# A change to a kernel

A Trainium2 kernel in Tile. Each change is traced through the code before it is run; then its result is given, and at the end why.

## The inputs

From the reference program:

~~~python
D_MODEL = 1024
BATCH = 1
SEQ = 512
DEPTH = 1
CHUNK = 64
Q_BLOCK = 128
D_A = D_MODEL // 2
N_A = 64
H_A = D_A // N_A
LORA_W = max(32, int(round(1.8 * D_A ** 0.5 / 32)) * 32)
LORA_A = max(32, int(round(1.8 * D_A ** 0.5 / 32)) * 32)
LORA_G = max(32, int(round(0.6 * D_A ** 0.8 / 32)) * 32)
LNX_EPS = 64e-5
D_B = D_MODEL // 2
HD_B = 64
H_B = D_B // HD_B
D_FF = ((8 * D_MODEL // 3 + 255) // 256) * 256
RMS_EPS = 1e-6
SHIFT_COLS = 3 * D_A + LORA_W + LORA_A + LORA_G
FOX_COLS = 3 * D_B + H_B
IN_COLS = SHIFT_COLS + FOX_COLS + 2 * D_MODEL
kernel_name = "rwkv7_fox_gated_macaron_block"
_drawn_inputs = setup_inputs
def setup_inputs(seed: int = 0) -> dict:
    key = jax.random.key(seed)
    ks = jax.random.split(key, 28)
    L = DEPTH
    f32 = jnp.float32
    def nrm(k, shape, scale):
        return jax.random.normal(k, shape, f32) * scale
    def gain(k, shape):
        return 1.0 + 0.05 * jax.random.normal(k, shape, f32)
    return {
        "x": nrm(ks[0], (BATCH, SEQ, D_MODEL), 1.0),
        "ffn1_norm": gain(ks[1], (L, D_MODEL)),
        "ffn1_w1": nrm(ks[2], (L, D_MODEL, D_FF), D_MODEL ** -0.5),
        "ffn1_w3": nrm(ks[3], (L, D_MODEL, D_FF), D_MODEL ** -0.5),
        "ffn1_w2": nrm(ks[4], (L, D_FF, D_MODEL), D_FF ** -0.5),
        "mix_norm": gain(ks[5], (L, D_MODEL)),
        "w_in": nrm(ks[6], (L, D_MODEL, IN_COLS), D_MODEL ** -0.5),
        "shift_mu": jax.random.uniform(ks[7], (L, SHIFT_COLS), f32),
        "rwkv_w0": jax.random.uniform(ks[8], (L, D_A), f32, -6.5, -1.5),
        "rwkv_w_up": nrm(ks[9], (L, LORA_W, D_A), 0.5 * LORA_W ** -0.5),
        "rwkv_a0": nrm(ks[10], (L, D_A), 0.1),
        "rwkv_a_up": nrm(ks[11], (L, LORA_A, D_A), LORA_A ** -0.5),
        "rwkv_g_up": nrm(ks[12], (L, LORA_G, D_A), LORA_G ** -0.5),
        "rwkv_k_k": 0.85 + 0.05 * jax.random.normal(ks[13], (L, D_A), f32),
        "rwkv_k_a": gain(ks[14], (L, D_A)),
        "rwkv_r_k": nrm(ks[15], (L, H_A, N_A), 0.1),
        "rwkv_lnx_g": gain(ks[16], (L, D_A)),
        "rwkv_lnx_b": nrm(ks[17], (L, D_A), 0.02),
        "rwkv_proj": nrm(ks[18], (L, D_A, D_MODEL), D_A ** -0.5),
        "fox_f_bias": 2.0 + 0.5 * jax.random.normal(ks[19], (L, H_B), f32),
        "fox_q_norm": gain(ks[20], (L, HD_B)),
        "fox_k_norm": gain(ks[21], (L, HD_B)),
        "fox_proj": nrm(ks[22], (L, D_B, D_MODEL), D_B ** -0.5),
        "w_out": nrm(ks[23], (L, D_MODEL, D_MODEL), D_MODEL ** -0.5),
        "ffn2_norm": gain(ks[24], (L, D_MODEL)),
        "ffn2_w1": nrm(ks[25], (L, D_MODEL, D_FF), D_MODEL ** -0.5),
        "ffn2_w3": nrm(ks[26], (L, D_MODEL, D_FF), D_MODEL ** -0.5),
        "ffn2_w2": nrm(ks[27], (L, D_FF, D_MODEL), D_FF ** -0.5),
        "final_norm": gain(jax.random.fold_in(key, 99), (D_MODEL,)),
    }
def setup_inputs(seed=0):
    import zlib
    import numpy as np
    out = dict(_drawn_inputs(seed))
    spreads = {}
    factors = {'rwkv_w_up': 8.0,
     'rwkv_a0': 5.371,
     'rwkv_k_k': 4.188,
     'rwkv_k_a': 3.855,
     'rwkv_lnx_g': 4.191,
     'rwkv_lnx_b': 8.0,
     'fox_q_norm': 7.86,
     'fox_k_norm': 8.0,
     'ffn2_norm': 3.047}
    for name, (base, spread) in spreads.items():
        noise = np.random.default_rng([zlib.crc32(name.encode()), seed]).standard_normal(out[name].shape)
        drawn = base * np.exp(spread * noise) if base else spread * noise
        out[name] = __import__('jax').numpy.asarray(drawn.astype(out[name].dtype))
    for name, factor in factors.items():
        out[name] = (out[name] * factor).astype(out[name].dtype)
    return out
~~~

## The kernel

This version passes the check below. Parts that the changes do not touch are left out, as marked.

~~~python
import math
from contextlib import ExitStack
import concourse.bass as bass
import concourse.tile as tile
from concourse import mybir
from concourse.masks import make_identity
from concourse._compat import with_exitstack
F32 = mybir.dt.float32
F32R = mybir.dt.float32r
BF16 = mybir.dt.bfloat16
AF = mybir.ActivationFunctionType
ALU = mybir.AluOpType
AX = mybir.AxisListType
PSUM = bass.MemoryType.PSUM
DRAM = bass.MemoryType.DRAM
P = 128
T = 512
D = 1024
KD = D // P
DFF = 2816
KF = DFF // P
DA = 512
NP = DA // P
C = 32
NC = T // C
NB = T // P
RMS_EPS = 1e-6
LNX_EPS = 64e-5
DEC = math.exp(-0.5)
PAR_FFN1, PAR_MIX, PAR_FFN2, PAR_MU = 0, 8, 16, 24
PAR_MUA, PAR_MUG = 36, 37
PAR_W0, PAR_A0, PAR_KK, PAR_KA, PAR_RK, PAR_LG, PAR_LB = 38, 42, 46, 50, 54, 58, 62
PAR_Q, PAR_K, PAR_F = 66, 67, 68
PAR_N = 69
COL_W = 3 * DA
COL_G = COL_W + 64
COL_Q = COL_W + 160
COL_KF = COL_Q + 512
COL_VF = COL_KF + 512
COL_F = COL_VF + 512
COL_GA = COL_F + 8
COL_GB = COL_GA + D
# ... lines 43 to 48 left out
    w_out, ffn2_norm, ffn2_w1, ffn2_w3, ffn2_w2, final_norm, out, dbg=None,
):
    nc = tc.nc
    dve, act, pool, pe = nc.vector, nc.scalar, nc.gpsimd, nc.tensor
    cp = ctx.enter_context(tc.tile_pool(name="cp", bufs=1))
    xp = ctx.enter_context(tc.tile_pool(name="xp", bufs=1))
    wp = ctx.enter_context(tc.tile_pool(name="wp", bufs=2))
    tp = ctx.enter_context(tc.tile_pool(name="tp", bufs=4))
    pm = ctx.enter_context(tc.tile_pool(name="pm", bufs=3, space=PSUM))
    pr = ctx.enter_context(tc.tile_pool(name="pr", bufs=3, space=PSUM))
    pf = ctx.enter_context(tc.tile_pool(name="pf", bufs=2, space=PSUM))
    dp = ctx.enter_context(tc.tile_pool(name="dp", bufs=1, space=DRAM))
    def dump(name, ap):
        if dbg is not None and name in dbg:
            nc.gpsimd.dma_start(dbg[name], ap)
    def bank(name, pool_=None):
        pool_ = pool_ or pm
        return pool_.tile([P, T], F32, tag="b", name=name)
    def tmp(name, shape=(P, T), dt=F32, tag="t", **kw):
        return tp.tile(list(shape), dt, tag=tag, name=name, **kw)
    ident = cp.tile([P, P], F32, name="ident")
    make_identity(nc, ident)
    identb = cp.tile([P, P], BF16, name="identb")
    dve.tensor_copy(identb[:], ident[:])
    ones = cp.tile([P, P], F32, name="ones")
    dve.memset(ones[:], 1.0)
    bones = cp.tile([P, P], F32, name="bones")
# ... lines 76 to 90 stand in the diff
        for j, strict in ((0, ALU.is_gt), (1, ALU.is_ge)):
            v = gmask[b * 32:(b + 1) * 32, j, :]
            pool.affine_select(out=v, in_=v, compare_op=strict, fill=0.0, base=0,
                               pattern=[[1, C]], channel_multiplier=-1)
    dmask = cp.tile([P, P], BF16, name="dmask")
    pool.memset(dmask[:], 0.0)
    pool.affine_select(out=dmask[:], in_=dmask[:], compare_op=ALU.is_ge, fill=-1e30, base=0,
                       pattern=[[-1, P]], channel_multiplier=1)
    sel = cp.tile([72, 8, P], BF16, name="sel")
    pool.memset(sel[:], 0.0)
    for b in range(3):
# ... lines 102 to 137 stand in the diff
            nc.sync.dma_start(raw[:, :, c0:c0 + src.shape[1]],
                              src.rearrange("(k p) c -> p k c", p=P))
        hi = wp.tile([P, kt, n], F32R, tag="whi", name="whi")
        lo = wp.tile([P, kt, n], F32R, tag="wlo", name="wlo")
        act.copy(hi[:], raw[:])
        dve.tensor_tensor(lo[:], raw[:], hi[:].bitcast(F32), op=ALU.subtract)
        return hi, lo
    def mm3(ps, whi, wlo, xhi, xlo, first, last):
# ... lines 146 to 151 stand in the diff
        else:
            dve.tensor_copy(dst_hi, src)
        dve.tensor_tensor(dst_lo, src, dst_hi.bitcast(F32), op=ALU.subtract)
    xctx = ExitStack()
    rtp = xctx.enter_context(tc.tile_pool(name="xr1", bufs=1, side="right"))
    xT = [rtp.tile([P, T], F32, name=f"xT{c}") for c in range(KD)]
# ... lines 158 to 164 stand in the diff
            hi = xp.tile([P, T], F32R, tag=f"xh{c}", name=f"xh{c}")
            lo = xp.tile([P, T], F32R, tag=f"xl{c}", name=f"xl{c}")
            dve.tensor_scalar(hi[:], xT[c][:], g, None, op0=ALU.mult)
# ... lines 168 to 173 stand in the diff
                act.activation(sq[:], xT[c][:], AF.Square)
                pool.tensor_tensor(s.acc[:], s.acc[:], sq[:], op=ALU.add)
            s.hi[c], s.lo[c] = hi, lo
            s.n += 1
        def finish(s):
# ... lines 179 to 203 stand in the diff
                c0 = j * P
                w1h, w1l = load_w([(0, w1[0][:, c0:c0 + P])], KD, P)
                w3h, w3l = load_w([(0, w3[0][:, c0:c0 + P])], KD, P)
                pa = bank("pa")
# ... lines 208 to 213 stand in the diff
                act.activation(sa[:], a[:], AF.Silu)
                b = tmp("fb")
                dve.tensor_tensor(b[:], pb[:], nrm.rstd[:], op=ALU.mult)
                h = tmp("fh")
                dve.tensor_tensor(h[:], b[:], sa[:], op=ALU.mult)
                hi = hp.tile([P, T], F32R, name=f"hh{j}")
                lo = hp.tile([P, T], F32R, name=f"hl{j}")
                split(hi[:], lo[:], h[:], "dve")
                hh.append(hi)
                hl.append(lo)
            for m in range(KD):
                ps = bank("pd")
                for k0, kn in ((0, 8), (8, 8), (16, 6)):
                    wh, wl = load_w([(0, w2[0][k0 * P:(k0 + kn) * P, m * P:(m + 1) * P])], kn, P)
                    for k in range(kn):
                        kk = k0 + k
                        mm3(ps[:], wh[:, k, :], wl[:, k, :], hh[kk][:], hl[kk][:], kk == 0, kk == KF - 1)
                dve.scalar_tensor_tensor(xT[m][:], ps[:], 0.5, xT[m][:], op0=ALU.mult, op1=ALU.add)
                nxt(m)
    mix = Norm(PAR_MIX)
    xsave = dp.tile([KD, P, T], F32, name="xsave")
# ... lines 235 to 242 stand in the diff
    W = w_in[0]
    def win(c0, n=P):
        return [(0, W[:, c0:c0 + n])]
    nrm2 = Norm(PAR_FFN2)
    with ExitStack() as mx:
        rp = mx.enter_context(tc.tile_pool(name="rp", bufs=1))
        sctx = ExitStack()
        sp = sctx.enter_context(tc.tile_pool(name="sp", bufs=1))
# ... lines 251 to 271 stand in the diff
        mix.cols(ps[0:96, :], wh, wl, 96)
# ... lines 273 to 316 stand in the diff
            act.activation(rn[:], rn[:], AF.Ln)
            act.activation(rn[:], rn[:], AF.Exp, scale=-0.5)
            dve.tensor_tensor(kk[:], kk[:], rn[:], op=ALU.mult)
            t = tmp("kt")
            dve.tensor_scalar(t[:], a[:], -1.0, pc(PAR_KA + p), op0=ALU.add, op1=ALU.mult)
            dve.scalar_tensor_tensor(k[:], t[:], 1.0, k[:], op0=ALU.add, op1=ALU.mult)
            ka = tmp("kka")
            pool.tensor_tensor(ka[:], kk[:], a[:], op=ALU.mult)
            BK = t2.tile([P, NC, 2, C], F32, name="BK", tag="BK", bufs=2)
            dve.tensor_tensor(BK[:, :, 0, :], ch(ka), ch(Pi), op=ALU.mult)
            dve.tensor_tensor(BK[:, :, 1, :], ch(k), ch(Pi), op=ALU.mult)
            for q in range(2):
# ... lines 329 to 345 stand in the diff
                for q in range(2):
                    s = slice(q * 64, (q + 1) * 64)
                    o = slice((1 - q) * 64, (2 - q) * 64)
                    for c in range(8):
                        cc = g * 8 + c
                        pe.matmul(gp[o, c], BK[s, cc], G[p][q][s, cc], start=True, stop=True)
                for q in range(2):
                    o = slice((1 - q) * 64, (2 - q) * 64)
                    dve.tensor_tensor(
                        G[p][q][o, g * 8:(g + 1) * 8].rearrange("p c a t -> p c (a t)"),
                        gp[o].rearrange("p c a t -> p c (a t)"),
                        gmask[o].rearrange("p a t -> p (a t)").unsqueeze(1).broadcast_to([64, 8, 2 * C]),
                        op=ALU.mult)
            for q in range(2):
                r0 = (1 - q) * 64
# ... lines 361 to 369 stand in the diff
        for t in range(1, C):
            pv = Tall[:, C * C:C * C + t * t].rearrange("p (a b) -> p a b", b=t)
# ... lines 372 to 442 stand in the diff
        nf = tmp("nf", (72, T))
        act.activation(nf[FR, :], fz[FR, :], AF.Abs)
# ... lines 445 to 453 stand in the diff
        dve.tensor_tensor(nf[FR, :], fz[FR, :], cst[0:8, :], op=ALU.subtract)
# ... lines 455 to 474 stand in the diff
        rtok = rp.tile([P, NB], F32, name="rtok")
        dve.tensor_copy(rtok[:], rtk[:, 0:NB])
        vw = [load_w([(0, W[k0 * P:(k0 + 2) * P, COL_VF:COL_VF + 512])], 2, 512) for k0 in range(0, KD, 2)]
        vt = []
        vps = [bank(f"pv{b}", q_) for b, q_ in zip(range(NB), (pm, pm, pf, pf))]
        for kg, (wh, wl) in enumerate(vw):
            for b in range(NB):
                bs = slice(b * P, (b + 1) * P)
                for k in range(2):
                    kk = kg * 2 + k
                    mm3(vps[b][:], mix.hi[kk][:, bs], mix.lo[kk][:, bs], wh[:, k, :], wl[:, k, :],
                        kk == 0, kk == KD - 1)
        for b in range(NB):
# ... lines 488 to 501 stand in the diff
                    bs = slice(b * P, n)
                    lp = pf.tile([P, T], F32, tag="b", name="lp")
# ... lines 504 to 596 stand in the diff
    with tc.tile_pool(name="fin", bufs=1) as fp:
        fg = fp.tile([P, D], F32, name="fg")
        nc.gpsimd.dma_start(fg[:], final_norm.unsqueeze(0).broadcast_to([P, D]))
        for b in range(NB):
            bs = slice(b * P, (b + 1) * P)
# ... lines 602 to 608 left out
            for g in range(2):
                sq = tmp("osq")
# ... lines 611 to 620 left out
def kernel(**inputs):
# ... lines 622 to 626 left out
    for name in _INS:
        a = np.ascontiguousarray(inputs[name])
        arrays[f"in_{name}_dram"] = a
        args.append(nc.dram_tensor(f"in_{name}_dram", a.shape, mybir.dt.from_np(a.dtype), kind="ExternalInput").ap())
# ... lines 631 to 635 left out
~~~

## The check

Each version is built for the chip and then run in the instruction-level simulator with its race detector on. The run must end, and the outputs must be finite and agree with the reference within bounds. A version can fail by a data race, a semaphore race, a deadlock, NaN or inf, wrong values, a read of memory that it has not written, or a refusal by the build. The simulator fills memory that was never written with NaN and refuses most reads of bytes that still belong to an earlier tile. Tile gives a tile its slot at its first write; tiles of one tag take their slots in the order in which the code first writes them, while other ready work may be reordered; a deadlock over slots is found when the kernel is built.

## Change 1, to the kernel above

~~~diff
--- before.py
+++ after.py
@@ -76,15 +76,14 @@
     dve.memset(bones[:], 0.0)
     dve.memset(bones[0:64, 0:64], 1.0)
     dve.memset(bones[64:128, 64:128], 1.0)
+    bonesr = cp.tile([P, P], F32R, name="bonesr")
+    dve.tensor_copy(bonesr[:], bones[:])
     epsr = cp.tile([P, 1], F32, name="epsr")
     dve.memset(epsr[:], RMS_EPS)
     epsl = cp.tile([P, 1], F32, name="epsl")
     dve.memset(epsl[:], LNX_EPS)
     onec = cp.tile([P, 1], F32, name="onec")
     dve.memset(onec[:], 1.0)
-    cmask = cp.tile([P, T], F32, name="cmask")
-    pool.memset(cmask[:], 1.0)
-    pool.memset(cmask[:].rearrange("p (c t) -> p c t", t=C)[:, :, 0:1], 0.0)
     gmask = cp.tile([P, 2, C], F32, name="gmask")
     pool.memset(gmask[:], 1.0)
     for b in range(4):
@@ -102,36 +101,6 @@
         v = sel[b * 32:b * 32 + 8]
         pool.affine_select(out=v, in_=v, compare_op=ALU.not_equal, fill=1.0, base=0,
                            pattern=[[-1, 8], [0, P]], channel_multiplier=1)
-    rows = cp.tile([PAR_N, P], F32, name="rows")
-    pool.memset(rows[:], 0.0)
-    def par_rows(r, n, ap, w=P):
-        nc.gpsimd.dma_start(rows[r:r + n, 0:w], ap.rearrange("(a b) -> a b", b=w))
-    par_rows(PAR_FFN1, 8, ffn1_norm[0])
-    par_rows(PAR_MIX, 8, mix_norm[0])
-    par_rows(PAR_FFN2, 8, ffn2_norm[0])
-    par_rows(PAR_MU, 12, shift_mu[0, 0:COL_W])
-    par_rows(PAR_MUA, 1, shift_mu[0, COL_W:COL_G], 64)
-    par_rows(PAR_MUG, 1, shift_mu[0, COL_G:COL_Q], 96)
-    for r, ap in ((PAR_W0, rwkv_w0), (PAR_A0, rwkv_a0), (PAR_KK, rwkv_k_k), (PAR_KA, rwkv_k_a),
-                  (PAR_LG, rwkv_lnx_g), (PAR_LB, rwkv_lnx_b)):
-        par_rows(r, 4, ap[0])
-    nc.gpsimd.dma_start(rows[PAR_RK:PAR_RK + 4, :], rwkv_r_k[0].rearrange("(a h) n -> a (h n)", h=2))
-    for r, ap in ((PAR_Q, fox_q_norm), (PAR_K, fox_k_norm)):
-        for h in range(2):
-            nc.gpsimd.dma_start(rows[r:r + 1, h * 64:(h + 1) * 64], ap)
-    nc.gpsimd.dma_start(rows[PAR_F:PAR_F + 1, 64:72], fox_f_bias)
-    par = cp.tile([P, PAR_N], F32, name="par")
-    ptp = bank("ptp")
-    pe.transpose(ptp[:, 0:PAR_N], rows[:], ident[0:PAR_N, 0:PAR_N])
-    dve.tensor_copy(par[:], ptp[:, 0:PAR_N])
-    dve.tensor_scalar(par[:, PAR_Q:PAR_Q + 1], par[:, PAR_Q:PAR_Q + 1], 0.125, None, op0=ALU.mult)
-    def pc(i):
-        return par[:, i:i + 1]
-    loraw = cp.tile([P, DA], F32, name="loraw")
-    nc.gpsimd.dma_start(loraw[0:32, :], rwkv_w_up[0])
-    nc.gpsimd.dma_start(loraw[32:64, :], rwkv_a_up[0])
-    gup = cp.tile([96, DA], F32, name="gup")
-    nc.gpsimd.dma_start(gup[:], rwkv_g_up[0])
     def load_w(aps, kt, n):
         raw = wp.tile([P, kt, n], F32, tag="raw", name="raw", bufs=3)
         for c0, src in aps:
@@ -146,6 +115,16 @@
         pe.matmul(ps, whi, xhi, start=first, stop=False)
         pe.matmul(ps, whi, xlo, start=False, stop=False)
         pe.matmul(ps, wlo, xhi, start=False, stop=last)
+    def ln_act(out, in_, **kw):
+        pre = act.preload_act_table_set("natural_log_exp_and_others")
+        tc.keep_in_program_order(pre)
+        tc.keep_in_program_order(act.activation(out, in_, AF.Ln, **kw))
+    def headsum(ps, src):
+        hi, lo = tmp("shi", dt=F32R), tmp("slo", dt=F32R)
+        dve.tensor_copy(hi[:], src)
+        dve.tensor_tensor(lo[:], src, hi[:].bitcast(F32), op=ALU.subtract)
+        pe.matmul(ps, bonesr[:], hi[:], start=True, stop=False)
+        pe.matmul(ps, bonesr[:], lo[:], start=False, stop=True)
     def split(dst_hi, dst_lo, src, hi_eng="act"):
         if hi_eng == "act":
             act.copy(dst_hi, src)
@@ -158,7 +137,7 @@
     class Norm:
         def __init__(s, gain):
             s.hi, s.lo, s.gain, s.n = [None] * KD, [None] * KD, gain, 0
-            s.acc = xp.tile([P, T], F32, tag="acc", name="acc")
+            s.acc = None
             s.rstd = None
         def add(s, c):
             g = pc(s.gain + c)
@@ -168,6 +147,7 @@
             dve.scalar_tensor_tensor(lo[:], xT[c][:], g, hi[:].bitcast(F32),
                                      op0=ALU.mult, op1=ALU.subtract)
             if s.n == 0:
+                s.acc = xp.tile([P, T], F32, tag="acc", name="acc", bufs=2)
                 act.activation(s.acc[:], xT[c][:], AF.Square)
             else:
                 sq = tmp("sq")
@@ -179,25 +159,60 @@
             ps = bank("ssum")
             pe.matmul(ps[:], ones[:], s.acc[:], start=True, stop=True)
             ln = tmp("rln")
-            act.activation(ln[:], ps[:], AF.Ln, bias=epsr[:, 0:1], scale=1.0 / D)
+            ln_act(ln[:], ps[:], bias=epsr[:, 0:1], scale=1.0 / D)
             s.rstd = xp.tile([P, T], F32, tag="rstd", name="rstd")
             act.activation(s.rstd[:], ln[:], AF.Exp, scale=-0.5)
         def cols(s, ps, whi, wlo, m):
             for k in range(KD):
                 mm3(ps, whi[:, k, 0:m], wlo[:, k, 0:m], s.hi[k][:], s.lo[k][:], k == 0, k == KD - 1)
+    par = cp.tile([P, PAR_N], F32, name="par")
+    def pc(i):
+        return par[:, i:i + 1]
+    g1 = rtp.tile([8, P], F32, name="g1")
+    nc.scalar.dma_start(g1[:], ffn1_norm[0].rearrange("(a b) -> a b", b=P))
+    gtp = bank("gtp")
+    pe.transpose(gtp[:, 0:8], g1[:], ident[0:8, 0:8])
+    dve.tensor_copy(par[:, 0:8], gtp[:, 0:8])
     nrm = Norm(PAR_FFN1)
     with tc.tile_pool(name="x0", bufs=1) as x0:
-        xin = x0.tile([P, NB, D], F32, name="xin")
-        for b in range(NB):
-            nc.sync.dma_start(xin[:, b, :], x[0, b * P:(b + 1) * P, :])
+        xin = [x0.tile([P, NB, D // 4], F32, name=f"xin{g}") for g in range(4)]
+        for g in range(4):
+            nc.sync.dma_start(xin[g][:], x[0, :, g * 256:(g + 1) * 256].rearrange("(b p) c -> p b c", p=P))
         for c in range(KD):
             ps = bank("xtp")
             for b in range(NB):
-                pe.transpose(ps[:, b * P:(b + 1) * P], xin[:, b, c * P:(c + 1) * P], ident[:])
+                pe.transpose(ps[:, b * P:(b + 1) * P], xin[c // 2][:, b, (c % 2) * P:(c % 2 + 1) * P], ident[:])
             act.copy(xT[c][:], ps[:])
             nrm.add(c)
-    nrm.finish()
-    def ffn(nrm, w1, w3, w2, nxt):
+    rows = rtp.tile([PAR_N, P], F32, name="rows")
+    loraw = cp.tile([P, DA], F32, name="loraw")
+    gup = cp.tile([96, DA], F32, name="gup")
+    pool.memset(rows[:], 0.0)
+    def load_params():
+        def par_rows(r, n, ap, w=P):
+            nc.sync.dma_start(rows[r:r + n, 0:w], ap.rearrange("(a b) -> a b", b=w))
+        par_rows(PAR_MIX, 8, mix_norm[0])
+        par_rows(PAR_FFN2, 8, ffn2_norm[0])
+        par_rows(PAR_MU, 12, shift_mu[0, 0:COL_W])
+        par_rows(PAR_MUA, 1, shift_mu[0, COL_W:COL_G], 64)
+        par_rows(PAR_MUG, 1, shift_mu[0, COL_G:COL_Q], 96)
+        for r, ap in ((PAR_W0, rwkv_w0), (PAR_A0, rwkv_a0), (PAR_KK, rwkv_k_k), (PAR_KA, rwkv_k_a),
+                      (PAR_LG, rwkv_lnx_g), (PAR_LB, rwkv_lnx_b)):
+            par_rows(r, 4, ap[0])
+        nc.sync.dma_start(rows[PAR_RK:PAR_RK + 4, :], rwkv_r_k[0].rearrange("(a h) n -> a (h n)", h=2))
+        for r, ap in ((PAR_Q, fox_q_norm), (PAR_K, fox_k_norm)):
+            for h in range(2):
+                nc.sync.dma_start(rows[r:r + 1, h * 64:(h + 1) * 64], ap)
+        nc.sync.dma_start(rows[PAR_F:PAR_F + 1, 64:72], fox_f_bias)
+        nc.sync.dma_start(loraw[0:32, :], rwkv_w_up[0])
+        nc.sync.dma_start(loraw[32:64, :], rwkv_a_up[0])
+        nc.sync.dma_start(gup[:], rwkv_g_up[0])
+    def place_params():
+        ptp = bank("ptp")
+        pe.transpose(ptp[:, 0:PAR_N], rows[:], ident[0:PAR_N, 0:PAR_N])
+        dve.tensor_copy(par[:, 8:PAR_N], ptp[:, 8:PAR_N])
+        dve.tensor_scalar(par[:, PAR_Q:PAR_Q + 1], par[:, PAR_Q:PAR_Q + 1], 0.125, None, op0=ALU.mult)
+    def ffn(nrm, w1, w3, w2, nxt, during=()):
         with tc.tile_pool(name="hp", bufs=1) as hp:
             hh, hl = [], []
             for j in range(KF):
@@ -208,6 +223,10 @@
                 nrm.cols(pa[:], w1h, w1l, P)
                 pb = bank("pb")
                 nrm.cols(pb[:], w3h, w3l, P)
+                if j == 0:
+                    nrm.finish()
+                if j in during:
+                    during[j]()
                 a = tmp("fa")
                 dve.tensor_tensor(a[:], pa[:], nrm.rstd[:], op=ALU.mult)
                 sa = tmp("fs")
@@ -235,8 +254,7 @@
     def mix_add(c):
         nc.gpsimd.dma_start(xsave[c], xT[c][:])
         mix.add(c)
-    ffn(nrm, ffn1_w1, ffn1_w3, ffn1_w2, mix_add)
-    mix.finish()
+    ffn(nrm, ffn1_w1, ffn1_w3, ffn1_w2, mix_add, {2: load_params, 10: place_params})
     for c in range(KD):
         dump(f"x1_{c}", xT[c][:])
     xctx.close()
@@ -251,21 +269,25 @@
         pctx = ExitStack()
         t2 = pctx.enter_context(tc.tile_pool(name="t2", bufs=1, side="right"))
         def shifted(ps, rows, mu, name, pool_=None, extra=None):
-            u = tp.tile([P, T + 1], F32, tag="u", name="u", bufs=2)
+            u = t2.tile([P, T + 1], F32, tag="u", name="u", bufs=2)
             n = extra or rows
             dve.tensor_tensor(u[0:n, 1:T + 1], ps[0:n, :], mix.rstd[0:n, :], op=ALU.mult)
             pool.memset(u[0:rows, 0:1], 0.0)
             df = tmp("df")
             pool.tensor_tensor(df[0:rows, :], u[0:rows, 0:T], u[0:rows, 1:T + 1], op=ALU.subtract)
-            o = (pool_ or t2).tile([P, T], F32, name=name, tag=name)
+            if isinstance(pool_, bass.AP):
+                o = pool_
+            else:
+                o = pool_.tile([P, T], F32, name=name, tag=name)
             dve.scalar_tensor_tensor(o[0:rows, :], df[0:rows, :], pc(mu)[0:rows, :], u[0:rows, 1:T + 1],
                                      op0=ALU.mult, op1=ALU.add)
             return o, u
         wh, wl = load_w([(0, W[:, COL_W:COL_W + 64]), (64, W[:, COL_F:COL_F + 8])], KD, 72)
         ps = bank("pl")
         mix.cols(ps[0:72, :], wh, wl, 72)
-        la, u = shifted(ps, 64, PAR_MUA, "la", extra=72)
-        fz = rp.tile([72, T], F32, name="fz")
+        mix.finish()
+        la, u = shifted(ps, 64, PAR_MUA, "la", rp, extra=72)
+        fz = la
         dve.tensor_scalar(fz[64:72, :], u[64:72, 1:T + 1], pc(PAR_F)[64:72, :], None, op0=ALU.add)
         wh, wl = load_w(win(COL_G, 96), KD, 96)
         ps = bank("pl")
@@ -273,44 +295,64 @@
         lg, _ = shifted(ps, 96, PAR_MUG, "lg", rp)
         act.activation(la[0:32, :], la[0:32, :], AF.Tanh)
         act.activation(lg[0:96, :], lg[0:96, :], AF.Sigmoid)
+        cmask = t2.tile([P, T], F32, name="cmask")
+        pool.memset(cmask[:], 1.0)
+        pool.memset(cmask[:].rearrange("p (c t) -> p c t", t=C)[:, :, 0:1], 0.0)
         G = [[sp.tile([P, NC, 2, C], F32, name=f"G{p}{q}") for q in range(2)] for p in range(NP)]
         BKe = [sp.tile([P, NC, 2, C], F32, name=f"BKe{p}") for p in range(NP)]
         PC = rp.tile([P, NP, NC], F32, name="PC")
         Ld = dp.tile([P, C, C], F32, name="Ld")
         Td = dp.tile([P, C, C], F32, name="Td")
-        vs, bons = [], []
+        V4 = rp.tile([P, NP, T], F32, name="V4")
+        vs, bons = [V4[:, p] for p in range(NP)], []
         ch = lambda t: t[:].rearrange("p (c t) -> p c t", t=C)
+        RD = sp.tile([P, 8, NP, 2, 64], F32, name="RD")
+        Tall = sp.tile([P, 2 * C * C], F32, name="Tall")
+        alt = {n: RD[:, 6 + i].rearrange("p a b c -> p (a b c)") for i, n in enumerate(("k", "r"))}
+        alt["Pi"], alt["kk"] = Tall[:, 0:T], Tall[:, T:2 * T]
+        alt["Pp"] = Tall[:, 2 * T:2 * T + NC * (C + 1)]
+        def prep(name, p, n=T):
+            if p % 2:
+                return alt[name]
+            t = t2.tile([P, n], F32, name=name, tag=name)
+            return t[:]
+        zslots = [h for g in G[3] for h in (g[:, 0:8], g[:, 8:16])] + [BKe[3][:, 0:8], BKe[3][:, 8:16]]
+        zslots = [h.rearrange("p c a t -> p (c a t)") for h in zslots] + [RD[:, 4 + i].rearrange("p a b c -> p (a b c)") for i in range(2)]
+        za = []
+        for p in range(NP):
+            za.append((zslots[2 * p], zslots[2 * p + 1]))
+            for r0, par0, o in ((0, PAR_W0, zslots[2 * p]), (32, PAR_A0, zslots[2 * p + 1])):
+                ps = bank("pz", pf)
+                pe.matmul(ps[:], loraw[r0:r0 + 32, p * P:(p + 1) * P], la[r0:r0 + 32, :], start=True, stop=True)
+                sg = act.activation(o, ps[:], AF.Sigmoid, bias=pc(par0 + p))
         for p in range(NP):
             kps = bank("pk")
             mix.cols(kps[:], *load_w(win(DA + p * P), KD, P), P)
-            k, _ = shifted(kps, P, PAR_MU + 4 + p, "k")
+            k, _ = shifted(kps, P, PAR_MU + 4 + p, "k", prep("k", p))
             rps = bank("pk")
             mix.cols(rps[:], *load_w(win(p * P), KD, P), P)
-            r, _ = shifted(rps, P, PAR_MU + p, "r")
+            r, _ = shifted(rps, P, PAR_MU + p, "r", prep("r", p))
             vps = bank("pk")
             mix.cols(vps[:], *load_w(win(2 * DA + p * P), KD, P), P)
-            v, _ = shifted(vps, P, PAR_MU + 8 + p, f"v{p}", rp)
-            vs.append(v)
-            za = []
-            for r0, par0, nm in ((0, PAR_W0, "z"), (32, PAR_A0, "a")):
-                ps = bank("pz")
-                pe.matmul(ps[:], loraw[r0:r0 + 32, p * P:(p + 1) * P], la[r0:r0 + 32, :], start=True, stop=True)
-                o = t2.tile([P, T], F32, name=nm, tag=nm)
-                act.activation(o[:], ps[:], AF.Sigmoid, bias=pc(par0 + p))
-                za.append(o)
-            cz, a = za
+            v, _ = shifted(vps, P, PAR_MU + 8 + p, f"v{p}", vs[p])
+            cz, a = za[p]
             dve.tensor_tensor_scan(cz[:], cmask[:], cz[:], initial=0.0, op0=ALU.mult, op1=ALU.add)
-            Pp = t2.tile([P, NC, C + 1], F32, name="Pp", tag="Pp")
+            Pp = prep("Pp", p, NC * (C + 1)).rearrange("p (c t) -> p c t", t=C + 1)
             pool.memset(Pp[:, :, 0:1], 1.0)
-            act.activation(Pp[:, :, 1:C + 1], ch(cz), AF.Exp, scale=-DEC)
-            Pi = t2.tile([P, T], F32, name="Pi", tag="Pi")
+            if p == 0:
+                with tc.issue_after(sg.ins):
+                    pre = act.preload_act_table_set("natural_log_exp_and_others")
+            ex = act.activation(Pp[:, :, 1:C + 1], ch(cz), AF.Exp, scale=-DEC)
+            if p == 0:
+                tc.keep_in_program_order(ex)
+            Pi = prep("Pi", p)
             act.activation(Pi[:], cz[:], AF.Exp, scale=DEC)
             pool.tensor_copy(PC[:, p, :], Pp[:, :, C])
-            kk = t2.tile([P, T], F32, name="kk", tag="kk")
+            kk = prep("kk", p)
             dve.tensor_scalar(kk[:], k[:], pc(PAR_KK + p), None, op0=ALU.mult)
             sq = tmp("ksq")
             act.activation(sq[:], kk[:], AF.Square)
-            ps = bank("pn")
+            ps = bank("pn", pf)
             pe.matmul(ps[:], bones[:], sq[:], start=True, stop=True)
             rn = tmp("krn")
             dve.tensor_scalar(rn[:], ps[:], 1e-24, None, op0=ALU.max)
@@ -329,17 +371,17 @@
                 s = slice(q * 64, (q + 1) * 64)
                 dve.scalar_tensor_tensor(G[p][q][s, :, 0, :], ch(kk)[s], -1.0, Pp[s, :, 0:C],
                                          op0=ALU.mult, op1=ALU.mult)
-                dve.tensor_tensor(G[p][q][s, :, 1, :], ch(r)[s], Pp[s, :, 1:C + 1], op=ALU.mult)
-            dve.tensor_tensor(BKe[p][:].rearrange("p c a t -> p c (a t)"),
+                pool.tensor_tensor(G[p][q][s, :, 1, :], ch(r)[s], Pp[s, :, 1:C + 1], op=ALU.mult)
+            pool.tensor_tensor(BKe[p][:].rearrange("p c a t -> p c (a t)"),
                               BK[:].rearrange("p c a t -> p c (a t)"),
                               Pp[:, :, C:C + 1].broadcast_to([P, NC, 2 * C]), op=ALU.mult)
             rk = tmp("rk")
             dve.scalar_tensor_tensor(rk[:], r[:], pc(PAR_RK + p), k[:], op0=ALU.mult, op1=ALU.mult)
-            ps = bank("pn")
+            ps = bank("pn", pf)
             pe.matmul(ps[:], bones[:], rk[:], start=True, stop=True)
             bon = rp.tile([P, T], F32, name=f"bon{p}")
             dve.tensor_tensor(bon[:], ps[:], v[:], op=ALU.mult)
-            dve.tensor_scalar(bon[:], bon[:], pc(PAR_LB + p), None, op0=ALU.add)
+            act.activation(bon[:], bon[:], AF.Identity, bias=pc(PAR_LB + p))
             bons.append(bon)
             for g in range(2):
                 gp = pr.tile([P, 8, 2, C], F32, tag="b", name="gp")
@@ -361,9 +403,9 @@
                 un = (p * 2 + q) * NC
                 nc.gpsimd.dma_start(Ld[un:un + NC].rearrange("c s t -> s c t"), G[p][q][r0:r0 + C, :, 0, :])
                 pool.memset(G[p][q][r0:r0 + C, :, 0, :], 0.0)
-        Lu = t2.tile([P, C, C], F32, name="Lu", tag="BK", bufs=2)
-        nc.gpsimd.dma_start(Lu[:], Ld[:])
-        Tall = sp.tile([P, 2 * C * C], F32, name="Tall")
+        pctx.close()
+        Lu = RD[:, 2:4].rearrange("p a b c d -> p (a b c d)").rearrange("p (s t) -> p s t", t=C)
+        nc.gpsimd.dma_start(Lu, Ld[:])
         TT = Tall[:, 0:C * C].rearrange("p (a b) -> p a b", b=C)
         pool.memset(TT, 0.0)
         pool.memset(Tall[:, 0:C * C:C + 1], 1.0)
@@ -372,71 +414,72 @@
             dve.tensor_tensor(pv, TT[:, 0:t, 0:t],
                               Lu[:, 0:t, t].unsqueeze(1).broadcast_to([P, t, t]), op=ALU.mult)
             dve.tensor_reduce(TT[:, 0:t, t], pv, axis=AX.X, op=ALU.add)
-        Tt = Tall[0:64].rearrange("p (a c t) -> p a c t", a=NP, c=NC)
         nc.gpsimd.dma_start(Td[:], TT)
+        dve.memset(Tall[:], 0.0)
+        Tb = Tall[:].rearrange("p (a c t) -> p a c t", a=2, c=NC)
         tv = Td[:].rearrange("(p q c) s t -> p q s c t", p=NP, q=2)
         for p in range(NP):
             for q in range(2):
-                nc.gpsimd.dma_start(Tt[q * C:(q + 1) * C, p], tv[p, q])
-        pctx.close()
+                o = (p // 2) * 64 + q * C
+                nc.gpsimd.dma_start(Tb[o:o + C, p % 2, :, q * C:(q + 1) * C], tv[p, q])
         def heads():
             return [(p, q) for p in range(NP) for q in range(2)]
         def half(q):
             return slice(q * 64, (q + 1) * 64)
-        Rs = [sp.tile([P, NP, 2, 64], F32, name=f"R{i}") for i in range(2)]
+        Rs, Ds = [RD[:, i] for i in range(4)], [RD[:, 4 + i] for i in range(4)]
         for q in range(2):
             pool.memset(Rs[0][half(q), :, q, :], 0.0)
-            for i in range(2):
+            for i in range(4):
                 o = (1 - q) * 64
                 pool.memset(Rs[i][o:o + 32, :, q, :], 0.0)
-        for c in range(NC):
-            R, Rn = Rs[c % 2], Rs[1 - c % 2]
-            cs = slice(c * C, (c + 1) * C)
+        def stage(c):
             vp = pr.tile([P, NP, 2, 64], F32, tag="b", name="vp")
             for p in range(NP):
-                pe.transpose(vp[0:C, p].rearrange("p a b -> p (a b)"), vs[p][:, cs], ident[:])
-            for q in range(2):
-                o = 32 + (1 - q) * 64
-                act.copy(R[o:o + 32, :, q, :], vp[0:C, :, q, :])
-            Dt = sp.tile([P, NP, 2, 64], F32, tag="Dt", name="Dt", bufs=2)
+                pe.transpose(vp[0:64, p].rearrange("p a b -> p (a b)"), vs[p][:, c * C:(c + 2) * C], ident[:])
             bp = pr.tile([P, NP, 2, 64], F32, tag="b", name="bp")
             for p in range(NP):
-                pe.transpose(bp[0:64, p].rearrange("p a b -> p (a b)"),
-                             BKe[p][:, c].rearrange("p a b -> p (a b)"), ident[:])
-            for q in range(2):
-                act.copy(Dt[half(1 - q), :, q, :], bp[0:64, :, q, :])
-                pool.tensor_tensor(Dt[half(q), :, q, :],
-                                   ident[half(q), half(q)].unsqueeze(1).broadcast_to([64, NP, 64]),
-                                   PC[half(q), :, c:c + 1].broadcast_to([64, NP, 64]), op=ALU.mult)
-            xps = pr.tile([P, NP, 64], F32, tag="b", name="xps")
+                pe.transpose(bp[:, p].rearrange("p a b -> p (a b)"),
+                             BKe[p][:, c:c + 2].rearrange("p c a b -> p (c a b)"), ident[:])
+            for j in range(2):
+                Rj, Dj = Rs[(c + j) % 4], Ds[(c + j) % 4]
+                for q in range(2):
+                    o = 32 + (1 - q) * 64
+                    act.copy(Rj[o:o + 32, :, q, :], vp[j * C:(j + 1) * C, :, q, :])
+                    act.copy(Dj[half(1 - q), :, q, :], bp[half(j), :, q, :])
+                    pool.tensor_tensor(Dj[half(q), :, q, :],
+                                       ident[half(q), half(q)].unsqueeze(1).broadcast_to([64, NP, 64]),
+                                       PC[half(q), :, c + j:c + j + 1].broadcast_to([64, NP, 64]), op=ALU.mult)
+        stage(0)
+        for c in range(NC):
+            R, Rn, Dt = Rs[c % 4], Rs[(c + 1) % 4], Ds[c % 4]
+            cs = slice(c * C, (c + 1) * C)
+            xps = pr.tile([P, 2, 64], F32, tag="b", name="xps")
             for p, q in heads():
-                pe.matmul(xps[q * C:(q + 1) * C, p, :], G[p][q][:, c, 0, :], R[:, p, q, :], start=True, stop=True)
-            Xs = sp.tile([64, NP, 64], F32, tag="Xs", name="Xs", bufs=2)
-            dve.tensor_copy(Xs[:], xps[0:64])
+                o = (p // 2) * 64 + q * C
+                pe.matmul(xps[o:o + C, p % 2, :], G[p][q][:, c, 0, :], R[:, p, q, :], start=True, stop=True,
+                          tile_position=(0, o))
+            Xs = sp.tile([P, 2, 64], F32, tag="Xs", name="Xs", bufs=2)
+            dve.tensor_copy(Xs[:], xps[:])
             ups = pr.tile([P, NP, 64], F32, tag="b", name="ups")
-            for p, q in heads():
-                o = (1 - q) * 64
-                pe.matmul(ups[o:o + 32, p, :], Tt[q * C:(q + 1) * C, p, c, :], Xs[q * C:(q + 1) * C, p, :],
-                          start=True, stop=True)
-            dve.tensor_copy(R[64:96, :, 0, :], ups[64:96])
-            act.copy(R[0:32, :, 1, :], ups[0:32])
+            for p in range(NP):
+                h = half(p // 2)
+                pe.matmul(ups[0:64, p, :], Tb[h, p % 2, c, :], Xs[h, p % 2, :], start=True, stop=True)
+            dve.tensor_copy(R[64:96, :, 0, :], ups[0:32])
+            act.copy(R[0:32, :, 1, :], ups[32:64])
             if c + 1 < NC:
                 sps = pr.tile([P, NP, 64], F32, tag="b", name="sps")
                 for p, q in heads():
                     pe.matmul(sps[half(q), p, :], Dt[:, p, q, :], R[:, p, q, :], start=True, stop=True)
                 dve.tensor_copy(Rn[0:64, :, 0, :], sps[0:64])
                 act.copy(Rn[64:128, :, 1, :], sps[64:128])
+            if c % 2 == 0 and c + 2 < NC:
+                stage(c + 2)
             yps = pr.tile([P, NP, C], F32, tag="b", name="yps")
             for p, q in heads():
                 pe.matmul(yps[half(q), p, :], R[:, p, q, :], G[p][q][:, c, 1, :], start=True, stop=True)
-            for p in range(NP):
-                if p % 2:
-                    act.copy(vs[p][:, cs], yps[:, p, :])
-                else:
-                    dve.tensor_copy(vs[p][:, cs], yps[:, p, :])
+            dve.tensor_copy(V4[:, :, cs], yps[:])
         for p in range(NP):
-            dump(f"y_{p}", vs[p][:])
-        sctx.close()
+            dump(f"y_{p}", vs[p])
         fctx = ExitStack()
         t2 = fctx.enter_context(tc.tile_pool(name="fx", bufs=1, side="right"))
         FR = slice(64, 72)
@@ -445,9 +488,7 @@
         act.activation(nf[FR, :], nf[FR, :], AF.Exp, scale=-1.0)
         act.activation(nf[FR, :], nf[FR, :], AF.Ln, bias=onec[FR, 0:1])
         dve.scalar_tensor_tensor(nf[FR, :], fz[FR, :], 0.0, nf[FR, :], op0=ALU.min, op1=ALU.subtract)
-        fone = tmp("fone", (72, T))
-        pool.memset(fone[FR, :], 1.0)
-        dve.tensor_tensor_scan(fz[FR, :], fone[FR, :], nf[FR, :], initial=0.0, op0=ALU.mult, op1=ALU.subtract)
+        dve.tensor_tensor_scan(fz[FR, :], ones[FR, 0:1].broadcast_to([8, T]), nf[FR, :], initial=0.0, op0=ALU.mult, op1=ALU.subtract)
         cst = rp.tile([72, T], BF16, name="cst")
         pool.memset(cst[:], 0.0)
         dve.tensor_copy(cst[0:8, :], fz[FR, :])
@@ -455,20 +496,24 @@
         dve.tensor_copy(cst[32:40, :], nf[FR, :])
         dve.tensor_tensor(nf[FR, :], nf[FR, :], cst[32:40, :], op=ALU.subtract)
         dve.tensor_copy(cst[64:72, :], nf[FR, :])
-        def qk(c0, par0, name):
-            o = t2.tile([P, T], F32, tag="qk", name=name, bufs=4)
-            ps = bank("pq")
-            mix.cols(ps[:], *load_w(win(c0), KD, P), P)
-            dve.tensor_tensor(o[:], ps[:], mix.rstd[:], op=ALU.mult)
-            sq = tmp("qsq")
-            act.activation(sq[:], o[:], AF.Square)
-            p2 = bank("pq2")
-            pe.matmul(p2[:], bones[:], sq[:], start=True, stop=True)
-            rn = tmp("qrn")
-            act.activation(rn[:], p2[:], AF.Ln, bias=epsr[:, 0:1], scale=1.0 / 64)
-            act.activation(rn[:], rn[:], AF.Exp, scale=-0.5)
-            dve.scalar_tensor_tensor(o[:], o[:], pc(par0), rn[:], op0=ALU.mult, op1=ALU.mult)
-            return o
+        def load_qk(p):
+            both = []
+            for c0, par0 in ((COL_Q, PAR_Q), (COL_KF, PAR_K)):
+                o = t2.tile([P, T], F32, tag="qk", name=f"qk{p}", bufs=6)
+                ps = bank("pq")
+                mix.cols(ps[:], *load_w(win(c0 + p * P), KD, P), P)
+                dve.tensor_tensor(o[:], ps[:], mix.rstd[:], op=ALU.mult)
+                both.append((o, par0))
+            for o, par0 in both:
+                sq = tmp("qsq")
+                act.activation(sq[:], o[:], AF.Square)
+                ps = bank("pq2")
+                headsum(ps[:], sq[:])
+                rn = tmp("qrn")
+                act.activation(rn[:], ps[:], AF.Ln, bias=epsr[:, 0:1], scale=1.0 / 64)
+                act.activation(rn[:], rn[:], AF.Exp, scale=-0.5)
+                dve.scalar_tensor_tensor(o[:], o[:], pc(par0), rn[:], op0=ALU.mult, op1=ALU.mult)
+            qks[p] = (both[0][0], both[1][0])
         rtk = pf.tile([P, T], F32, tag="b", name="rtk")
         for b in range(NB):
             pe.matmul(rtk[:, b:b + 1], mix.rstd[0:1, b * P:(b + 1) * P], ones[0:1, 0:1], start=True, stop=True)
@@ -488,14 +533,23 @@
             o = t2.tile([P, T], F32, name=f"vt{b}")
             dve.tensor_scalar(o[:], vps[b][:], rtok[:, b:b + 1], None, op0=ALU.mult)
             vt.append(o)
+        gsave = dp.tile([2, KD, P, T], F32, name="gsave")
+        def gate(m):
+            for i, c0 in enumerate((COL_GA, COL_GB)):
+                ps = bank("pgt")
+                mix.cols(ps[:], *load_w(win(c0 + m * P), KD, P), P)
+                g = xp.tile([P, T], F32, tag="acc", name="gs", bufs=2)
+                dve.tensor_tensor(g[:], ps[:], mix.rstd[:], op=ALU.mult)
+                nc.sync.dma_start(gsave[i, m], g[:])
         yb = []
+        qks = {}
+        load_qk(0)
+        load_qk(1)
         for p in range(NP):
-            qp = qk(COL_Q + p * P, PAR_Q, f"q{p}")
-            kp = qk(COL_KF + p * P, PAR_K, f"k{p}")
+            qp, kp = qks[p]
             ops_ = bank("po")
             for q in range(2):
                 h = 2 * p + q
-                pts = []
                 mx_ = tp.tile([P, 2 * NB], F32, tag="mx", name="mx", bufs=2)
                 for b in range(NB):
                     n = (b + 1) * P
@@ -504,93 +558,103 @@
                     pe.matmul(lp[:, 0:n], qp[half(q), bs], kp[half(q), 0:n], start=True, stop=False)
                     pe.matmul(lp[:, 0:n], sel[:, h, :], cst[:, 0:n], start=False, stop=False)
                     pe.matmul(lp[:, bs], identb[:], dmask[:], start=False, stop=True)
-                    dve.tensor_reduce(mx_[:, b:b + 1], lp[:, 0:n], axis=AX.X, op=ALU.max)
-                    dve.tensor_scalar(mx_[:, b:b + 1], mx_[:, b:b + 1], -1.0, None, op0=ALU.mult)
-                    pt = t2.tile([P, T], F32, tag="pt", name="pt", bufs=3)
-                    act.activation(pt[:, 0:n], lp[:, 0:n], AF.Exp, bias=mx_[:, b:b + 1],
-                                   accum_out=mx_[:, NB + b:NB + b + 1])
-                    dve.reciprocal(mx_[:, NB + b:NB + b + 1], mx_[:, NB + b:NB + b + 1])
-                    dve.tensor_scalar(pt[:, 0:n], pt[:, 0:n], mx_[:, NB + b:NB + b + 1], None, op0=ALU.mult)
-                    pts.append(pt)
-                for sb in range(NB):
+                    mb, sb_ = mx_[:, b:b + 1], mx_[:, NB + b:NB + b + 1]
+                    dve.tensor_reduce(mb, lp[:, 0:n], axis=AX.X, op=ALU.max)
+                    dve.tensor_scalar(mb, mb, -1.0, None, op0=ALU.mult)
+                    pt = t2.tile([P, T], F32, tag="pt", name="pt", bufs=2)
+                    act.activation(pt[:, 0:n], lp[:, 0:n], AF.Exp, bias=mb, accum_out=sb_)
+                    dve.reciprocal(sb_, sb_)
+                    dve.tensor_scalar(pt[:, 0:n], pt[:, 0:n], sb_, None, op0=ALU.mult)
                     tpp = pf.tile([P, T], F32, tag="b", name="tpp")
-                    for b in range(sb, NB):
-                        pe.transpose(tpp[:, b * P:(b + 1) * P], pts[b][:, sb * P:(sb + 1) * P], ident[:])
+                    for k in range(b + 1):
+                        pe.transpose(tpp[:, k * P:(k + 1) * P], pt[:, k * P:(k + 1) * P], ident[:])
                     tr = t2.tile([P, T], F32, tag="tr", name="tr", bufs=2)
-                    act.copy(tr[:, sb * P:T], tpp[:, sb * P:T])
-                    pe.matmul(ops_[half(q), sb * P:T], vt[sb][:, h * 64:(h + 1) * 64], tr[:, sb * P:T],
-                              start=sb == 0, stop=sb == NB - 1)
-            o = rp.tile([P, T], F32, name=f"yb{p}")
+                    act.copy(tr[:, 0:n], tpp[:, 0:n])
+                    for k in range(b + 1):
+                        pe.matmul(ops_[half(q), bs], vt[k][:, h * 64:(h + 1) * 64], tr[:, k * P:(k + 1) * P],
+                                  start=k == 0, stop=k == b)
+            o = t2.tile([P, T], F32, name=f"yb{p}", tag="qk", bufs=6)
             act.copy(o[:], ops_[:])
             yb.append(o)
             dump(f"o_{p}", o[:])
+            gate(2 * p)
+            if p + 2 < NP:
+                load_qk(p + 2)
+            gate(2 * p + 1)
+        sctx.close()
+        mp = mx.enter_context(tc.tile_pool(name="mp", bufs=1))
+        def pair_tiles(i):
+            return (mp.tile([P, T], F32R, name=f"sh{i}", tag=f"sh{i}"),
+                    mp.tile([P, T], F32R, name=f"sl{i}", tag=f"sl{i}"))
+        def gated(i, m, wt, y):
+            g = mp.tile([P, T], F32, tag="g", name="g", bufs=2)
+            nc.sync.dma_start(g[:], gsave[i, m])
+            if i == 1 and m >= 2:
+                with tc.issue_after(last.ins):
+                    act.activation(g[:], g[:], AF.Sigmoid)
+            else:
+                act.activation(g[:], g[:], AF.Sigmoid)
+            wh, wl = load_w([(0, wt[0][:, m * P:(m + 1) * P])], NP, P)
+            ps = bank("ppj")
+            for k in range(NP):
+                mm3(ps[:], wh[:, k, :], wl[:, k, :], y[k][0][:], y[k][1][:], k == 0, k == NP - 1)
+            return g, ps
+        ya = []
+        last = None
+        for p in range(NP):
+            y = vs[p]
+            ps = bank("pg", pr)
+            headsum(ps[:], y)
+            dve.scalar_tensor_tensor(y, ps[:], -1.0 / 64, y, op0=ALU.mult, op1=ALU.add)
+            sq = tmp("ysq")
+            act.activation(sq[:], y, AF.Square)
+            ps = bank("pg", pr)
+            headsum(ps[:], sq[:])
+            rn = tmp("yrn")
+            if p == 0:
+                ln_act(rn[:], ps[:], bias=epsl[:, 0:1], scale=1.0 / 64)
+            else:
+                act.activation(rn[:], ps[:], AF.Ln, bias=epsl[:, 0:1], scale=1.0 / 64)
+            last = act.activation(rn[:], rn[:], AF.Exp, scale=-0.5)
+            dve.tensor_tensor(y, y, rn[:], op=ALU.mult)
+            dve.scalar_tensor_tensor(y, y, pc(PAR_LG + p), bons[p][:], op0=ALU.mult, op1=ALU.add)
+            ps = bank("pg", pr)
+            pe.matmul(ps[:], gup[:, p * P:(p + 1) * P], lg[0:96, :], start=True, stop=True)
+            dve.tensor_tensor(y, y, ps[:], op=ALU.mult)
+            dump(f"ya_{p}", y)
+            hi = mp.tile([P, T], F32R, name=f"yah{p}")
+            lo = mp.tile([P, T], F32R, name=f"yal{p}")
+            split(hi[:], lo[:], y)
+            ya.append((hi, lo))
+        ybs = [pair_tiles(p) for p in range(NP)]
+        for p in range(NP):
+            split(ybs[p][0][:], ybs[p][1][:], yb[p][:])
         fctx.close()
         rtp = ctx.enter_context(tc.tile_pool(name="xr2", bufs=1, side="right"))
         xT[:] = [rtp.tile([P, T], F32, name=f"xS{c}") for c in range(KD)]
         for c in range(KD):
             nc.gpsimd.dma_start(xT[c][:], xsave[c])
-        mp = mx.enter_context(tc.tile_pool(name="mp", bufs=1))
-        yah, yal, ybh, ybl = [], [], [], []
-        for p in range(NP):
-            hi = mp.tile([P, T], F32R, name=f"ybh{p}")
-            lo = mp.tile([P, T], F32R, name=f"ybl{p}")
-            split(hi[:], lo[:], yb[p][:])
-            ybh.append(hi)
-            ybl.append(lo)
-        for p in range(NP):
-            y = vs[p]
-            ps = bank("pg")
-            pe.matmul(ps[:], bones[:], y[:], start=True, stop=True)
-            dve.scalar_tensor_tensor(y[:], ps[:], -1.0 / 64, y[:], op0=ALU.mult, op1=ALU.add)
-            sq = tmp("ysq")
-            act.activation(sq[:], y[:], AF.Square)
-            ps = bank("pg")
-            pe.matmul(ps[:], bones[:], sq[:], start=True, stop=True)
-            rn = tmp("yrn")
-            act.activation(rn[:], ps[:], AF.Ln, bias=epsl[:, 0:1], scale=1.0 / 64)
-            act.activation(rn[:], rn[:], AF.Exp, scale=-0.5)
-            dve.tensor_tensor(y[:], y[:], rn[:], op=ALU.mult)
-            dve.scalar_tensor_tensor(y[:], y[:], pc(PAR_LG + p), bons[p][:], op0=ALU.mult, op1=ALU.add)
-            ps = bank("pg")
-            pe.matmul(ps[:], gup[:, p * P:(p + 1) * P], lg[0:96, :], start=True, stop=True)
-            dve.tensor_tensor(y[:], y[:], ps[:], op=ALU.mult)
-            dump(f"ya_{p}", y[:])
-            hi = mp.tile([P, T], F32R, name=f"yah{p}")
-            lo = mp.tile([P, T], F32R, name=f"yal{p}")
-            split(hi[:], lo[:], y[:])
-            yah.append(hi)
-            yal.append(lo)
-        mh, ml = [], []
+        mb = []
         for m in range(KD):
-            ms = slice(m * P, (m + 1) * P)
-            gates = []
-            for c0, nm in ((COL_GA, "ga"), (COL_GB, "gb")):
-                ps = bank("pgt")
-                mix.cols(ps[:], *load_w(win(c0 + m * P), KD, P), P)
-                g = tmp(nm)
-                dve.tensor_tensor(g[:], ps[:], mix.rstd[:], op=ALU.mult)
-                act.activation(g[:], g[:], AF.Sigmoid)
-                gates.append(g)
-            for g, wt, yh, yl in ((gates[0], rwkv_proj, yah, yal), (gates[1], fox_proj, ybh, ybl)):
-                wh, wl = load_w([(0, wt[0][:, ms])], NP, P)
-                ps = bank("ppj")
-                for k in range(NP):
-                    mm3(ps[:], wh[:, k, :], wl[:, k, :], yh[k][:], yl[k][:], k == 0, k == NP - 1)
-                dve.tensor_tensor(g[:], ps[:], g[:], op=ALU.mult)
-            pool.tensor_tensor(gates[0][:], gates[0][:], gates[1][:], op=ALU.add)
-            hi = mp.tile([P, T], F32R, name=f"mh{m}")
-            lo = mp.tile([P, T], F32R, name=f"ml{m}")
-            split(hi[:], lo[:], gates[0][:])
-            mh.append(hi)
-            ml.append(lo)
+            g, ps = gated(1, m, fox_proj, ybs)
+            o = mp.tile([P, T], F32, name=f"mb{m}")
+            dve.tensor_tensor(o[:], ps[:], g[:], op=ALU.mult)
+            mb.append(o)
+        ms = []
+        for m in range(KD):
+            g, ps = gated(0, m, rwkv_proj, ya)
+            dve.tensor_tensor(g[:], ps[:], g[:], op=ALU.mult)
+            pool.tensor_tensor(mb[m][:], mb[m][:], g[:], op=ALU.add)
+            t = pair_tiles(m)
+            split(t[0][:], t[1][:], mb[m][:])
+            ms.append(t)
         for m in range(KD):
             wh, wl = load_w([(0, w_out[0][:, m * P:(m + 1) * P])], KD, P)
             ps = bank("pw")
             for k in range(KD):
-                mm3(ps[:], wh[:, k, :], wl[:, k, :], mh[k][:], ml[k][:], k == 0, k == KD - 1)
+                mm3(ps[:], wh[:, k, :], wl[:, k, :], ms[k][0][:], ms[k][1][:], k == 0, k == KD - 1)
             dve.tensor_tensor(xT[m][:], ps[:], xT[m][:], op=ALU.add)
             nrm2.add(m)
-    nrm2.finish()
     for c in range(KD):
         dump(f"x2_{c}", xT[c][:])
     ffn(nrm2, ffn2_w1, ffn2_w3, ffn2_w2, lambda m: None)
~~~

### Trace

1. The diff, in order.
- New `bonesr` (F32R); `cmask` moves to `t2`; `rows`, `loraw`, `gup` are loaded later, on `nc.sync`.
- New `ln_act`, `headsum`; `acc` is allocated at first use with `bufs=2`.
- `g1` fills `par[:, 0:8]`; `xin` becomes four tiles; `finish()` moves behind the first `cols`; hooks at j=2 and j=10.
- `u` moves to `t2`; `fz` aliases `la`; new `V4`, `RD`, `alt`, `zslots`; two products move to `pool`.
- `Lu` goes into `RD[:, 2:4]`; block-diagonal `Tb`; four `Rs` and `Ds`; `stage`; new layouts of `xps` and `ups`.
- Attention: `load_qk`, `pt` with `bufs=2`, per-block output groups, `gate` through `gsave`.
- Tail: `pair_tiles`, `gated`, `mb`; `sctx.close()` comes later.

2. Is `par` written before it is read? `nrm.add` reads columns 0..7, written from `gtp`. Columns 8..68 come from `place_params` at j=10, ahead of `mix_add` in the `m` loop. The DMAs at j=2 follow the memset of `rows`.

3. Do the `pm` slots suffice in `ffn`? At j=0, `pa`, `pb` and `ssum` take three of three; `ssum` needs only `acc` and gives `rstd`, which frees `pa` and `pb`. At j=10 the third slot goes to `ptp`. With `mix.finish()`, only `pl` and `ssum` are live. `rstd` has one slot, and its readers in FFN1 end before the new write.

4. Does `fz = la` clash? `shifted` writes `la[0:64]`; `fz` writes rows 64:72; Tanh touches 0:32. The rows are disjoint.

5. Are the `zslots` overwritten while live? The list is: p=0 `G[3][0]` halves, p=1 `G[3][1]` halves, p=2 `BKe[3]` halves, p=3 `RD[:,4]` and `RD[:,5]`. Each is 8·2·32 = 512 or 4·2·64 = 512 floats. `G[3]` and `BKe[3]` are rewritten only in trip p=3, whose own `cz` and `a` lie in `RD`. `alt` uses `RD[:,6]`, `RD[:,7]` and `Tall[:, 0:1552]` of 2048, all read out before `pool.memset(TT, 0.0)`. The new `pool` operands are SBUF only.

6. Does `Lu` collide with `Rs[2]` and `Rs[3]`? `RD[:, 2:4]` is 1024 floats = 32·32. The memsets of `Rs[i]` are written after the solve loop, so they wait on its reads. `Tall` is zeroed after the DMA to `Td` has read `TT`.

7. `stage(c)`. The last call is `stage(14)`, from c=12: columns 448:512 and chunks 14:16, in bounds. `vp` rows j·32.. hold chunk c+j and `bp` rows `half(j)` hold the same chunk. In trip c=0, `stage(2)` writes `Rs[2]`, `Rs[3]`, `Ds[2]`, `Ds[3]`, while `Rs[0]` and `Rs[1]` are in use. In c=2, `stage(4)` writes `Rs[0]` and `Rs[1]`, last read in c=0 and c=1. From c=4 the U rows hold old finite values, which meet the rows zeroed by `pool.memset(G[p][q][r0:r0 + C, :, 0, :], 0.0)`. `V4[:, :, cs]` overwrites only chunks already staged.

8. `xps` and `Tb` indices. Head (p,q) lands at rows (p//2)·64+q·32 and column p%2: offsets 0, 32, 64, 96 for both columns, so `Xs` is fully written. `Tb` viewed as a=2, c=16 gives t=64; the block for q sits at rows o:o+32 and columns q·32.., with zeros elsewhere. The product gives q=0 on output rows 0:32 and q=1 on rows 32:64, which is how the two copies into `R` take them. The values match.

9. Do the `ups` matmuls collide in PSUM? The line is `pe.matmul(ups[0:64, p, :], Tb[h, p % 2, c, :], Xs[h, p % 2, :], ...)` with `h = half(p // 2)`.
- p=0 and p=1 have operands on partitions 0:64, so row tile 0; output partitions 0:64, columns 0:128.
- p=2 and p=3 have operands on partitions 64:128, so row tile 64; output partitions 0:64, columns 128:256.
- `ups` is one tile of 256 floats, hence one bank, and all four matmuls write quadrants 0 and 1.

The Trainium skill, "PSUM — Partial Sum Buffer", states that different row tiles must not reach one bank at once, and that two such writes of one tiling mode into one bank × quadrant raise the collision error. The Trainium skill, "TensorE: Matmul & The Clock Gate", states that matmuls in different row groups run concurrently. All four become ready on the single copy into `Xs`, and Tile gives two TensorE instructions queue order only, so no wait lies between p=1 and p=2. The removed code sent row tile 0 to output o=64 and row tile 32 to o=0, which are different quadrants; that separation is gone. This is a bank conflict from c=0, on every chunk.

10. The other multi-row-tile places. The `pz` matmuls with r0=0 and r0=32 each take their own `bank("pz", pf)`. `xps`, `sps` and `yps` contract over all 128 partitions, one row tile. In `ups`, VectorE reads quadrant 0 and ScalarE quadrant 1, under Tile's bank tracking.

11. Attention output. Each block b opens a group with `start=k == 0` on columns `bs` and closes it at k=b before the next opens, so a later start clears bits of finished data only. `pt` is consumed in its own trip, so two slots suffice; `lp` and `tpp` share the two `pf` slots in sequence.

12. Do the six `qk` slots deadlock? In order of first write: q0, k0, q1, k1 (4), yb0 (5, then q0 and k0 are freed, leaving 3), q2, k2 (5), yb1 (6, then 4), q3, k3 (6). yb2 needs a slot: q2 and k2 are last read by the logits of p=2, which need no `qk` slot, so they free first. yb3 follows likewise. In `pm`, `ops_` is copied out before `gate`.

13. Tail. `gsave[i, m]` is written for m=0..7 by `gate(2p)` and `gate(2p+1)`. Tags `sh0..3` and `sl0..3` pass from `ybs` to `ms` after the eight `fox_proj` trips, which do not depend on `ms`. `issue_after(last.ins)` points back to an earlier ScalarE instruction. `nrm2.acc` is now allocated after the `gs` tiles.

14. Space. With `sp` open through attention, in KiB per partition: `sp` 32+16+16+8+1 = 73, `rp` about 21, `fx` 12+8+4+4 = 28, `xp` 32+4+2 = 38, `wp` 7·4 = 28, `tp` about 8, `cp` about 8.5. The sum is near 204.5 of about 208. In bytes: 74752 + 21824 + 28672 + 38912 + 28672 + 8256 + 8640 = 209728, against about 212,800, a margin of about 3 KiB. The tiles of the `fin` pool are partly left out and come later.

15. Weighing. Indices, aliases, slots and space close in steps 2 to 8 and 10 to 14, space narrowly. The build's handling of `tile_position=(0, 96)` and of the table preloads is not shown by the printed lines. The fault that follows from them is step 9: two row tiles write one bank × quadrant of `ups` with nothing but queue order, first at chunk 0. The forecast is a PSUM bank conflict.

Verdict before the run: it fails with a data race (chance of passing: 22 in 100).

### Result

The version failed with a data race.

~~~text
PsumBankConflict: PSUM bank conflict (core 0): PE WRITE(ups_3761) and the earlier PE WRITE(ups_3761) both use PSUM bank 4, partitions 0-31, and nothing orders them: the earlier instruction is PE instruction #2476 and engine PE is only synchronized with PE instructions through #2471. PSUM collision: two Tensor Engine matmuls from different row tiles (stationary operands at SBUF partitions 0 and 64, tiling mode 64x64) write the same PSUM bank quadrant (partitions 0-63 and 0-63) without ordering. The PE array runs different row tiles of one tiling mode concurrently; on trn2 this is NRT error 1004 (PSUM_COLLISION) at 4 or more fp32 columns per matmul and silently wrong sums at 1-2 columns.
Prior Instruction I-3763 :  PE Matmult out=[dt.float32@ups_3761_set+64:[[256, 64], [1, 64]]] in=[dt.float32@Xs_3759_set+64:[[128, 64], [1, 64]], dt.float32@Tall_2793_set+1088:[[2048, 64], [1, 64]]] start_tensor_calc=True stop_tensor_calc=True tile_size=(64, 64) tile_position=(0, 0) 
Current Instruction I-3764 :  PE Matmult out=[dt.float32@ups_3761_set+128:[[256, 64], [1, 64]]] in=[dt.float32@Xs_3759_set+8192:[[128, 64], [1, 64]], dt.float32@Tall_2793_set+131136:[[2048, 64], [1, 64]]] start_tensor_calc=True stop_tensor_calc=True tile_size=(64, 64) tile_position=(64, 0) 
~~~

## Trying a fix

Step 9 found it: `I-3763` is p=1 (stationary at partition 0) and `I-3764` is p=2 (partition 64), both writing partitions 0-63 of bank 4. Each row tile needs its own `ups` bank; the block-diagonal `Tb` can stay. No other printed row-tile pair of one tiling mode shares a bank quadrant.

~~~diff
--- before.py
+++ after.py
@@ -461,10 +461,11 @@
             Xs = sp.tile([P, 2, 64], F32, tag="Xs", name="Xs", bufs=2)
             dve.tensor_copy(Xs[:], xps[:])
-            ups = pr.tile([P, NP, 64], F32, tag="b", name="ups")
+            ups = [pr.tile([P, 2, 64], F32, tag="b", name=f"ups{i}") for i in range(2)]
             for p in range(NP):
                 h = half(p // 2)
-                pe.matmul(ups[0:64, p, :], Tb[h, p % 2, c, :], Xs[h, p % 2, :], start=True, stop=True)
-            dve.tensor_copy(R[64:96, :, 0, :], ups[0:32])
-            act.copy(R[0:32, :, 1, :], ups[32:64])
+                pe.matmul(ups[p // 2][0:64, p % 2, :], Tb[h, p % 2, c, :], Xs[h, p % 2, :], start=True, stop=True)
+            for i in range(2):
+                dve.tensor_copy(R[64:96, 2 * i:2 * i + 2, 0, :], ups[i][0:32])
+                act.copy(R[0:32, 2 * i:2 * i + 2, 1, :], ups[i][32:64])
             if c + 1 < NC:
                 sps = pr.tile([P, NP, 64], F32, tag="b", name="sps")
~~~

Row tiles 0 and 64 now write two live PSUM tiles, hence two banks, and the copies put the same values into `R`. The three `pr` slots suffice: `xps` and the two `ups` tiles fill them, and `sps` takes the slot that the copy into `Xs` frees. SBUF use is unchanged. The remaining risk is a fault after chunk 0, in attention or the tail. A pass is likely. Chance of passing: 77 in 100.

The patched version passed the check.

The run confirms the fault gone; the patched version was not run on a chip. It cures the fault: row tiles write separate live banks. It spends a second `pr` slot and doubles the copies from `ups` into `R`.

"needs its own `ups` bank" is too strong for the check: the message counts quadrants, and the two row tiles of `gp[o, c]` share a bank in different quadrants and pass. By the per-bank wording that step 9 cites, `gp` would need mending as well. "after chunk 0" should read chunk 1, where the first run stopped.

## Why change 1 failed

The rule is in the message and in the Trainium skill, "PSUM — Partial Sum Buffer": two matmuls from different row tiles of one tiling mode must not write one bank × quadrant unordered.

Before the change, `ups[o:o + 32, p, :]` with `o = (1 - q) * 64` kept the two row tiles in different quadrants. On a chip, an overlap of the failing version's 64-column matmuls would raise the collision error.

The trace in hindsight. Step 9 decided it, naming the pair p=1, p=2 and the lost quadrant separation.

False as to what the check reports: "from c=0" (step 9) and "first at chunk 0" (step 15); the `Tall` offsets of the reported pair, 1088 = 1024 + 64 and 131136 = 64·2048 + 64, lie in c=1. At c=0 the matmuls also wait on the DMAs into `Tb`, so "ready on the single copy into `Xs`" fails there. A wait on a DMA does not by itself order two TensorE writes, and the message does not show why c=0 went unreported.

Incomplete: step 10's list of the other places leaves out `gp`, whose row tiles 0 and 64 write different quadrants, and `lp`. For q=1 the first matmul into `lp` has its operands at partition 64; the `sel` and `identb` matmuls that add to it contract over more than 64 rows, which is another tiling mode.

False: step 14's 8640 for `cp` and 21824 for `rp`; the printed tiles, padded to 32 bytes, give 9344 and 21792, total 210400, a margin of about 2,400.

Step 15's doubts on `tile_position=(0, 96)` and the table preloads, and the narrow space, are settled for the check: the patched version, which leaves those lines alone, was built and passed.

To carry over. When a change regroups small matmuls whose operands start at different SBUF partitions, list for each one its tiling mode, row tile, PSUM bank and output quadrants. Two row tiles of one tiling mode that write one bank × quadrant with only queue order between them can collide, even on disjoint columns.
